# A change to a kernel

A Trainium2 kernel in raw Bass. Each change is traced through the code before it is run; then its result is given, and at the end why.

## The inputs

From the reference program:

~~~python
D_MODEL = 1024
BATCH = 1
SEQ = 256
DEPTH = 2
N_A = DEPTH // 2
N_B = DEPTH - N_A
GLA_HEADS = 4
GLA_QK = D_MODEL // 2
GLA_V = D_MODEL
GLA_HEAD_K = GLA_QK // GLA_HEADS
GLA_HEAD_V = GLA_V // GLA_HEADS
GATE_RANK = 16
GATE_TAU = 16.0
GLA_CHUNK = 64
GLA_IN = 2 * GLA_QK + 2 * GLA_V + GATE_RANK
SB_HEADS = 16
SB_HEAD_DIM = D_MODEL // SB_HEADS
BLOCK_Q = 128
D_FF = 4 * D_MODEL
DEEPNORM_ALPHA = (2.0 * DEPTH) ** 0.25
DEEPNORM_BETA = (8.0 * DEPTH) ** -0.25
LN_EPS = 1e-5
RMS_EPS = 1e-6
HEAD_DIM = 64
N_FOX_HEADS = D_MODEL // (2 * HEAD_DIM)
N_RET_HEADS = D_MODEL // (2 * HEAD_DIM)
FOX_WIDTH = N_FOX_HEADS * HEAD_DIM
RET_WIDTH = N_RET_HEADS * HEAD_DIM
MIX_WIDTH = FOX_WIDTH + RET_WIDTH
D_FF_2 = -(-8 * D_MODEL // (3 * 128)) * 128
CONV_WIDTH = 3
PLE_DIM = 256
Q_BLOCK = 128
RET_CHUNK = 128
ROPE_BASE = 10000.0
NORM_EPS = 1e-6
GN_EPS = 1e-5
IN_SIZES = (FOX_WIDTH, FOX_WIDTH, FOX_WIDTH, N_FOX_HEADS, RET_WIDTH, RET_WIDTH, RET_WIDTH, RET_WIDTH)
def setup_inputs(seed=0):
    out = dict(first_inputs(seed))
    for name, value in second_inputs(seed + 1).items():
        if name != "x":
            out[name + "_2"] = value
    return out
def setup_inputs(seed=0):
    import zlib
    import numpy as np
    out = dict(_drawn_inputs(seed))
    spreads = {}
    factors = {'gla_b_a': 4.48,
     'gla_norm_g': 8.0,
     'forget_bias_2': 25.52,
     'conv_b_2': 8.0,
     'ple_norm_w_2': 5.037}
    for name, (base, spread) in spreads.items():
        noise = np.random.default_rng([zlib.crc32(name.encode()), seed]).standard_normal(out[name].shape)
        drawn = base * np.exp(spread * noise) if base else spread * noise
        out[name] = __import__('jax').numpy.asarray(drawn.astype(out[name].dtype))
    for name, factor in factors.items():
        out[name] = (out[name] * factor).astype(out[name].dtype)
    return out
~~~

## The kernel

This version passes the check below. Parts that the changes do not touch are left out, as marked.

~~~python
import concourse.bass as bass
from concourse import mybir
from contextlib import ExitStack
import numpy as np
S = 256
D = 1024
NT = D // 128
FF = 4096
FF2 = 2816
DEPTH = 2
CW = 2048
N_UP = FF // 256
# ... lines 13 to 17 left out
GLA_H, SB_H, FOX_H, RET_H = 4, 16, 8, 8
# ... lines 19 to 27 left out
C_IN = [C_B2 + PER_B2 * n for n in range(DEPTH)]
# ... lines 29 to 33 left out
RAW, SPLIT = 6, 3
# ... lines 35 to 43 left out
def build_program(nc, xT, xtok, lnp, wstream, wa1, wa2, wf, fbias, pT, params, consts, decay, out):
# ... lines 45 to 47 left out
    with ctx:
        def sb(name, shape, dt=f32):
            return ctx.enter_context(nc.sbuf_tensor(name, shape, dt))
        def sem(name):
            return ctx.enter_context(nc.semaphore(name))
# ... lines 53 to 55 left out
        hT = sb("hT", [128, NT, S])
        xs = sb("xs", [128, NT, 2, S], f32r)
        xhi, xlo = xs[:, :, 0, :], xs[:, :, 1, :]
# ... lines 59 to 82 left out
        def par(name, i):
            return pv[:, PV[name] + i:PV[name] + i + 1]
        ident, blk, tri, neg = (const(n, 128) for n in ("ident", "blk", "tri", "neg"))
# ... lines 86 to 95 left out
        yf, sqf, qf, kf, gf, hf = (flat(t) for t in (y, sq, qT, kT, gT, hT))
# ... lines 97 to 106 left out
        acc = ctx.enter_context(nc.psum_tensor("acc", [128, NT, S], f32))
        ring = ctx.enter_context(nc.psum_tensor("ring", [128, 4, 512], f32))
        def bank(i):
            return ring[:, i, :]
        def acc_bank(i):
            return acc[:, 2 * i:2 * i + 2, :].rearrange("p t s -> p (t s)")
        def in_bank(j):
            return j if j < 4 else j % 2
        raw_in = [sem(f"raw_in{i}") for i in range(RAW)]
        hi_made, lo_made = sem("hi_made"), sem("lo_made")
        chunk_used = sem("chunk_used")
        gemm_free = sem("gemm_free")
        v_half = sem("v_half")
        const_in, wa1_in, par_in, dec_in, p_in = (sem(n) for n in ("const_in", "wa1_in", "par_in", "dec_in", "p_in"))
        x_in = [sem(f"x_in{q}") for q in range(4)]
        half_in, half_hi, half_lo = sem("half_in"), sem("half_hi"), sem("half_lo")
        zeros_made = sem("zeros_made")
        piece_in = [sem(f"piece_in{q}") for q in range(3)] + [raw_in[0]]
        piece_hi, piece_lo = sem("piece_hi"), sem("piece_lo")
        out_made, out_in = sem("out_made"), sem("out_in")
        acc_zero, acc_done, out_done = sem("acc_zero"), sem("acc_done"), sem("out_done")
        xh_made, x_made, h_made = sem("xh_made"), sem("x_made"), sem("h_made")
        y_made, mean_done, yc_made = sem("y_made"), sem("mean_done"), sem("yc_made")
        sq_made, var_done, rs_made = (sem(n) for n in ("sq_made", "var_done", "rs_made"))
        up_half, half_cross, half_sum, half_sq, half_hid = (sem("last_" + n) for n in ("up", "cross", "sum", "sq", "hi"))
        hid_cross, hid_sq, hid_hi, hid_lo = (sem(n) for n in ("hid_cross", "hid_sq", "hid_hi", "hid_lo"))
        a_cross, a_sum, g_cross, g_sum = (sem(n) for n in ("a_cross", "a_sum", "g_cross", "g_sum"))
        a_copied, conv_step, conv_made, gelu_made = (sem(n) for n in ("a_copied", "conv_step", "conv_made", "gelu_made"))
        prod_made, prod_hi, prod_lo = sem("prod_made"), sem("prod_hi"), sem("prod_lo")
        p_hi, p_lo, sig_made = sem("p_hi"), sem("p_lo"), sem("sig_made")
        wf_made, r_col_done, r_col_copied = sem("wf_made"), sem("r_col_done"), sem("r_col_copied")
        silu_made, sq_summed = sem("silu_made"), sem("sq_summed")
        z_scaled, gelu_scaled = sem("z_scaled"), sem("gelu_scaled")
        pick_made = sem("pick_made")
        proj_done = sem("proj_done")
# ... lines 142 to 147 stand in the diff
             "a1_done", "a1_copied", "gate_done", "ln", "cum", "exp", "kend", "dec", "attd", "attc", "attm",
             "ktd", "ktc", "ud", "st", "od", "sq", "var", "rs"))
        signs_made = sem("signs_made")
        s_z, s_abs, s_ln, s_sp, s_hi, s_L, s_lw, s_w, s_wm, s_o = (sem("sb_" + n) for n in ("z", "abs", "ln", "sp", "hi", "L", "lw", "w", "wm", "o"))
        wf_in = sem("wf_in")
        f_part, f_copied = sem("fox_part"), sem("fox_copied")
        f_log, f_logit, f_ln, f_cum, f_z, f_mx, f_e, f_p, f_td, f_tc, f_o = (
            sem("fox_" + n) for n in ("log", "logit", "lnf", "cum", "z", "mx", "e", "p", "td", "tc", "o"))
        r_swap, r_rdy, r_s, r_m, r_o, r_vs, r_vc, r_sq, r_var, r_rs = (
            sem("ret_" + n) for n in ("swap", "rdy", "s", "m", "o", "vs", "vc", "sq", "var", "rs"))
        def tok(t, half):
            return slice(t * D + half * 512, t * D + half * 512 + 512)
        def ln_bank(n, t, half):
# ... lines 161 to 166 stand in the diff
            return x[:, 4 * half:4 * half + 4, t * 128:t * 128 + 128]
        def piece(q):
            return slice(q * 512, q * 512 + 512)
        def half(i):
            return slice(i * 1024, i * 1024 + 1024)
        def gains(n):
            return kf if n == 2 else sqf
        def sb_bank(h):
            return acc_bank(2 + h % 2) if h // 2 % 2 else bank(2 + h % 2)
        class Own:
            def __init__(self, eng, s):
                self.eng, self.s, self.n = eng, s, 0
            def mark(self, ins):
                self.n += 1
                ins.then_inc(self.s, 1)
# ... lines 182 to 184 left out
            def sync(self, ins):
                self.need(self.mark(ins))
# ... lines 187 to 210 left out
        def split_hi(act, c, m=0, per=RAW):
# ... lines 212 to 216 left out
            act.copy(whi[:, c % SPLIT, :], raw[:, c % RAW, :]).then_inc(hi_made, 1)
        def split_lo(dve, c, m=0, per=RAW):
# ... lines 219 to 223 left out
            dve.tensor_tensor(wlo[:, c % SPLIT, :], raw[:, c % RAW, :], whi[:, c % SPLIT, :].bitcast(f32),
                              ALU.subtract).then_inc(lo_made, 1)
        @block.tensor
        def _(pe):
# ... lines 228 to 231 left out
            def gemm(c, b, x_need=None, m=0, between=None):
# ... lines 233 to 235 left out
                if x_need is not None:
                    for k in range(NT):
                        if k % 2 == 0:
                            pe.wait_ge(x_made, 4 * x_need + k // 2 + 1)
# ... lines 240 to 252 left out
            def rows_wide(c, b, second, ts=(0, 1), X=None, before_second_bank=None):
                wh, wl = whi[:, c % SPLIT, :], wlo[:, c % SPLIT, :]
                pe.wait_ge(lo_made, c + 1)
                for t in ts:
                    at = slice(t * 128, t * 128 + 128)
                    in_two = X is not None and t == 1 and second == 0
                    if X is not None:
                        pe.wait_ge(*((first_lo, 2) if in_two else (x_made, 4 * X + 2 * t + second + 1)))
                    if t and before_second_bank is not None:
                        pe.wait_ge(gemm_free, before_second_bank)
                    for i in range(4):
                        if in_two and i == 2:
                            pe.wait_ge(x_made, 4 * X + 3)
# ... lines 266 to 281 left out
            def first_gemm():
# ... lines 283 to 285 left out
                for q in range(4):
                    pe.wait_ge(*((piece_lo, q + 1) if q < 3 else (lo_made, 1)))
                    pe.wait_ge(x_made, q + 1)
                    for k in (2 * q, 2 * q + 1):
                        for t in range(2):
                            w = slice(k * 256 + t * 128, k * 256 + t * 128 + 128)
                            mm = three(bank(0)[:, t * 256:t * 256 + 256], whi[:, 0, w], wlo[:, 0, w], xhi[:, k, :],
                                       xlo[:, k, :], k == 0 and t == 0, k == NT - 1, skip_group_check=True)
                mm.then_inc(chunk_used, 1)
            def wide_gemm(c, b, x_need=None, mc=0, between=None, by_halves=False):
                pe.wait_ge(lo_made, mc + (c + 1))
                wh, wl = whi[:, c % SPLIT, :], wlo[:, c % SPLIT, :]
                order = ([(k, t) for k in range(NT) for t in range(2)] if x_need is not None else
                         [(k, t) for t in range(2) for k in range(NT)])
                for k, t in order:
                    if x_need is not None and k % 2 == 0 and t == 0:
                        pe.wait_ge(x_made, 4 * x_need + k // 2 + 1)
# ... lines 303 to 305 left out
                    pe.matmul(bank(b + t)[:, 0:256], wl[:, w], xhi[:, k, :], start=k == 0, stop=False,
                              skip_group_check=True)
                    mm = pe.matmul(bank(b + t), wh[:, w], xs[:, k, :, :].rearrange("p a s -> p (a s)"), start=False,
                                   stop=k == NT - 1, skip_group_check=True)
                    if by_halves and k == NT - 1 and t == 0:
                        mm.then_inc(up_half, 1)
                mm.then_inc(chunk_used, 1)
            def wide_half(c, X, t):
                at = slice(t * 128, t * 128 + 128)
# ... lines 315 to 317 left out
                for k in range(NT):
                    if t == 1 and k == 0:
                        pe.wait_ge(first_lo, {2: 1, 5: 3}[X])
                    elif k % 4 == (2 if t == 1 and k < 4 else 0):
                        pe.wait_ge(x_made, 4 * X + 2 * t + k // 4 + 1)
                    for f in range(2):
                        w, o = slice(k * 256 + f * 128, k * 256 + f * 128 + 128), two(bank(f))
                        pe.matmul(o[:, 0, at], wl[:, w], xhi[:, k, at], start=t == 0 and k == 0, stop=False,
                                  skip_group_check=True)
                        mm = pe.matmul(o[:, :, at], wh[:, w], xs[:, k, :, at], start=False, stop=k == NT - 1,
# ... lines 328 to 340 stand in the diff
                        mm = three(two(acc_bank(1))[:, f, at], wh[:, w], wl[:, w], xhi[:, k, at], xlo[:, k, at],
                                   t == 0 and k == 0 and f == 0, k == NT - 1, skip_group_check=True)
                if t == 1:
                    mm.then_inc(chunk_used, 1)
            def rows_half(n, c, t, half, l1, l2, first, last, ks=range(2)):
                o, wh, wl = ln_bank(n, t, half), whi[:, c % SPLIT, :], wlo[:, c % SPLIT, :]
                for k in range(2):
                    w = slice(k * D + half * 512, k * D + half * 512 + 512)
                    at = slice(t * 128, t * 128 + 128)
                    pe.matmul(o, l1[:, k, at], wh[:, w], start=first and k == 0, stop=False, skip_group_check=True)
                    pe.matmul(o, l1[:, k, at], wl[:, w], start=False, stop=False, skip_group_check=True)
                    mm = pe.matmul(o, l2[:, k, at], wh[:, w], start=False, stop=last and k == 1, skip_group_check=True)
                return mm
            def busy(o, n):
                for _ in range(n):
                    pe.matmul(o, ident, cosT, start=True, stop=True, skip_group_check=True)
            def turn(n, t, src):
                for half in range(2):
                    in_two = n < 3 and t == 1 and half == 0
                    pe.wait_ge(*((first_h, n + 1) if in_two else (ln_h, 4 * n + 2 * t + half + 1)))
                    for f in range(4):
                        if in_two and f == 2:
                            mm.then_inc(first_T, 1)
# ... lines 364 to 370 stand in the diff
                for half in range(2):
                    rows_half(n, ca, 0, half, *xa, False, False)
                yield
                for half in range(2):
                    rows_half(n, cb, 0, half, *xb, False, True).then_inc(ln_acc, 1)
                for half in range(2):
# ... lines 377 to 379 left out
                turn(n, 0, src)
# ... lines 381 to 383 left out
                turn(n, 1, src)
            def rows_end(n, c0, X, early):
                def x_of(j):
                    return xhi[:, 2 * j:2 * j + 2, :], xlo[:, 2 * j:2 * j + 2, :]
                pe.wait_ge(lo_made, c0 + 3)
                pe.wait_ge(x_made, 4 * X + 3)
# ... lines 390 to 392 left out
                pe.wait_ge(x_made, 4 * X + 4)
                for _ in end:
                    pass
            def rows_product(n, c0, X, before_second, early):
                for j in range(2):
                    pe.wait_ge(lo_made, c0 + j + 1)
                    pe.wait_ge(x_made, 4 * X + j + 1)
                    for t in range(2):
                        if j == 0 and t == 1:
                            before_second()
                        for half in range(2):
                            mm = rows_half(n, c0 + j, t, half, xhi[:, 2 * j:2 * j + 2, :], xlo[:, 2 * j:2 * j + 2, :],
# ... lines 405 to 421 left out
            def ple_projection(c, L):
                pe.wait_ge(lo_made, c + 1)
                pe.wait_ge(p_lo, L + 1)
                for j in range(4):
                    pe.wait_ge(y_made, 4 * (2 + 3 * L) + j + 1)
# ... lines 427 to 432 left out
            def product_by_rows(c0, X, before_high, after_first):
                for j in range(4):
                    c = c0 + j
                    pe.wait_ge(lo_made, c + 1)
                    pe.wait_ge(x_made, 4 * X + j + 1)
# ... lines 438 to 469 left out
            def mlp(n, x_need, last_src, early):
                c0, free, h0, m1 = C_MLP[n], FREE[f"mlp{n}"], N_UP * n, 2 * n + 1
                def hid(i):
                    return hhi[:, i % 3, :, :], hlo[:, i % 3, :, :]
                def step(i, m=0):
                    cu = c0 + 2 * i - 1
                    if i > 1:
                        pe.wait_ge(gemm_free, m * 6 + (free + i - 1))
                    wide_gemm(cu, 2 * (i % 2), mc=m * 12, by_halves=i == N_UP - 1)
                    if i == N_UP - 1:
                        return
                    pe.wait_ge(hid_lo, m * 6 + (h0 + i))
                    pe.wait_ge(lo_made, m * 12 + (cu + 2))
                    for t in range(2):
                        for half in range(2):
                            mm = rows_half(m1, cu + 1, t, half, *hid(i - 1), i == 1, False)
                    mm.then_inc(chunk_used, 1)
                wide_half(c0, x_need, 1)
                for i in range(1, 3):
                    step(i)
                with pe.Fori(0, (N_UP - 4) // 6) as m:
                    for i in range(3, 9):
                        step(i, m)
                step(N_UP - 1)
                pe.wait_ge(hid_lo, h0 + N_UP - 1)
                pe.wait_ge(lo_made, c0 + 2 * N_UP - 1)
                end = last_two(m1, (c0 + 2 * N_UP - 2, *hid(N_UP - 2)), (c0 + 2 * N_UP - 1, *hid(N_UP - 1)), last_src, early)
                next(end)
                pe.wait_ge(hid_lo, h0 + N_UP)
                pe.wait_ge(lo_made, c0 + 2 * N_UP)
                for _ in end:
                    pass
# ... lines 502 to 625 left out
            def sb_first_rows():
                rows_wide(C_SB_IN, 0, 0, (0,), 3)
                pe.wait_ge(x_made, 4 * 3 + 2)
# ... lines 629 to 638 left out
            def sb_sums(h):
                b = sb_bank(h)
                high, low = (sp_part(t, h) for t in (hhi, hlo))
# ... lines 642 to 649 left out
            def sb_values(p):
                if p >= 4:
                    pe.wait_ge(x_made, 4 * 4 + p // 2 - 1)
# ... lines 653 to 664 left out
            def out_rows(j, t):
                if t == 0:
                    pe.wait_ge(lo_made, C_SB_O + j + 1)
                    pe.wait_ge(x_made, 4 * 4 + j + 1)
                for half in range(2):
                    mm = rows_half(2, C_SB_O + j, t, half, xhi[:, 2 * j:2 * j + 2, :], xlo[:, 2 * j:2 * j + 2, :], j == 0, False)
# ... lines 671 to 681 left out
            sb_values(5)
            pe.wait_ge(s_w, 14)
            out_rows(0, 1)
            sb_values(6)
            sb_sums(14)
            sb_sums(15)
# ... lines 688 to 694 stand in the diff
                    if L == 0:
                        pe.wait_ge(wf_made, 1)
                    pe.wait_ge(y_made, 4 * 3 * L + 4)
                    by_fours(wf_sb[:, L, :, :]).then_inc(f_part, 1)
                def forget_fold():
                    pe.wait_ge(f_copied, L + 1)
                    pe.matmul(acc[0:FOX_H, 1, :], fold, a1_sb, start=True, stop=True,
                              skip_group_check=True).then_inc(f_log, 1)
                def scale_column():
                    pe.wait_ge(rs_made, 3 * L + 1)
                    for t in range(2):
                        mm = pe.matmul(acc[:, 4, t:t + 1], rs1[:, t * 128:t * 128 + 128], ident[:, 0:1],
                                       start=(t == 0), stop=True, skip_group_check=True)
                    mm.then_inc(r_col_done, 1)
                def fox_scores(p):
# ... lines 710 to 715 left out
                    for part in range(4):
                        for h in (2 * p, 2 * p + 1):
# ... lines 718 to 722 left out
                            elif part == 1:
                                pe.matmul(b[:, 128:384], q[:, 128:256], k, start=False, stop=False,
                                          skip_group_check=True)
                            elif part == 2:
# ... lines 727 to 731 left out
                def fox_turn(p):
                    for h in (2 * p, 2 * p + 1):
                        b, P = bank(2 + h % 2), sqf[:, (h % 2) * 384:(h % 2) * 384 + 384]
                        pe.wait_ge(f_p, FOX_H * L + h + 1)
                        pe.transpose(b[:, 0:128], P[:, 0:128], ident)
                        pe.transpose(b[:, 128:256], P[:, 128:256], ident)
                        pe.transpose(b[:, 256:384], P[:, 256:384], ident).then_inc(f_td, 1)
# ... lines 739 to 741 left out
                    pe.wait_ge(f_tc, FOX_H * L + 2 * p + 2)
                    value_pair(p, p * 128, sqf[:, 768:1152], sqf[:, 1152:1536]).then_inc(f_o, 2)
                for j in range(14):
                    if j >= 4:
                        if j not in (5, 11):
                            pe.wait_ge(gemm_free, FREE[f"in{L}"] + (j - 3 if j < 6 else j - 1))
# ... lines 748 to 754 stand in the diff
                        forget_logits()
                    if j == 1:
                        squares_sum(3 * L, acc[:, 7, :])
                        forget_fold()
                    if j == 3:
# ... lines 760 to 784 left out
                def variances():
                    for e in range(2):
                        pe.wait_ge(r_sq, 2 * L + e + 1)
                        pe.wait_ge(x_made, 4 * (X + 1) + e + 1)
                        pe.matmul(acc_bank(e), blk, yf[:, 1024 + e * 512:1536 + e * 512], start=True,
# ... lines 790 to 799 left out
            for t in range(NT):
                pe.wait_ge(sq_made, 4 * 6 + (t // 2 + 1 if t < 6 else t - 2))
                mm = pe.matmul(bank(0)[:, 0:S], ones, sq[:, t, :], start=(t == 0), stop=(t == NT - 1))
            mm.then_inc(var_done, 1)
        @block.scalar
        def _(act):
            own = Own(act, act_own)
            for q in range(4):
                act.dma_start(pair(hT, q), xT[:, 2 * q:2 * q + 2, :]).then_inc(x_in[q], 16)
            def x_high(X, src, waits):
                for j in range(4):
                    act.wait_ge(*waits(j))
                    act.copy(pair(xhi, j), src(j)).then_inc(xh_made, 1)
            def from_h(X):
                return lambda j: (h_made, H_OF[X] + j + 1)
            def squares(n, src, made, base, last=False):
                for j in range(4):
                    act.wait_ge(made, base + j + 1)
                    if last and j == 3:
                        for t in (6, 7):
                            act.activation(sq[:, t, :], src[:, t, :], ACT.Square).then_inc(sq_made, 1)
                    else:
                        act.activation(pair(sq, j), pair(src, j), ACT.Square).then_inc(sq_made, 1)
# ... lines 823 to 828 left out
            def layer_norm(n, X, last=False):
                def scale(t):
                    act.wait_ge(ln_mean, 2 * n + t + 1)
                    st = ln_st[:, t, :]
                    own.sync(act.activation(gf[:, 0:1024], yf[:, t * D:t * D + D], ACT.Square, bias=st[:, 2:3],
                                            accum_out=st[:, 3:4]))
                    own.sync(act.activation(st[:, 4:5], st[:, 3:4], ACT.Ln, bias=eps_col[LN_EPS], scale=1 / D))
# ... lines 836 to 845 stand in the diff
                    if in_two:
                        act.wait_ge(first_T, n + 1)
                        act.copy(x_part(xhi, 1, 0)[:, 0:2, :], four(turn_bank(n, 1, 0))[:, 0:2, :]).then_inc(first_hi, 1)
                    act.wait_ge(ln_T, 4 * n + 2 * t + half + 1)
                    b = four(acc_bank(1) if in_two else turn_bank(n, t, half))
                    k = slice(2 if in_two else 0, 4)
                    act.copy(x_part(xhi, t, half)[:, k, :], b[:, k, :]).then_inc(xh_made, 1)
                def keep(t, half):
                    act.wait_ge(x_made, 4 * X + 2 * t + half + 1)
                    return act.copy(x_part(hT, t, half), four(turn_bank(n, t, half)))
                def ahead_high(part):
# ... lines 857 to 861 left out
                    ins = act.copy(whi[:, c % SPLIT, cols], raw[:, c % RAW, cols])
                    if part:
                        ins.then_inc(hi_made, 1)
                scale(0)
                ahead_high(0)
                (high_weighted if last else high)(0, 0)
                (high_weighted if last else high)(0, 1)
                ahead_high(1)
                scale(1)
                if last:
                    act.wait_ge(ln_h, 4 * n + 2)
                    keep(0, 0)
                for half in range(2):
                    (high_weighted if last else high)(1, half)
# ... lines 876 to 882 stand in the diff
            def weighted_high(n, w, i0, j):
                act.wait_ge(y_made, 4 * n + j + 1)
                for t in (2 * j, 2 * j + 1):
                    ins = act.activation(xhi[:, t, :], hT[:, t, :], ACT.Copy, scale=par(w, i0 + t))
                ins.then_inc(xh_made, 1)
            def squares_of_h(n, last=False):
                squares(n, hT, y_made, 4 * n, last)
            def evacuate(c, n, dest, between, first_row, rows_done):
                for j in range(n):
                    split_hi(act, c + j + AHEAD)
                    row = j - first_row
                    if row in (1, 3):
                        b = j % 4 - 1
                        act.wait_ge(v_half, rows_done + row // 2 + 1)
                        act.copy(v_rows(0, row // 2), bank(b)).then_inc(gemm_free, 1)
                        act.wait_ge(chunk_used, c + j + 1)
                        act.copy(v_rows(1, row // 2), bank(b + 1)).then_inc(gemm_free, 1)
                    elif row not in (0, 2):
# ... lines 901 to 910 left out
            def mlp(n):
                c0, free, h0 = C_MLP[n], FREE[f"mlp{n}"], N_UP * n
                def crossed(c, i, m=0):
                    act.wait_ge(chunk_used, m * 12 + (c + 1))
                    act.copy(pair(qT, i % 3), cross_half(2 * (i % 2))).then_inc(hid_cross, 1)
                def high(i, m=0):
                    s = i % 3
                    act.wait_ge(hid_sq, m * 6 + (h0 + i + 1))
                    act.copy(hhi[:, s, :, :], pair(qT, s)).then_inc(hid_hi, 1)
                def step(i, m=0):
                    cu = c0 + 2 * i - 1
                    split_hi(act, cu + AHEAD, m, 12)
                    crossed(cu, i, m)
                    high(i, m)
                    split_hi(act, cu + 1 + AHEAD, m, 12)
                split_hi(act, c0 + AHEAD)
                crossed(c0, 0)
                high(0)
                for i in range(1, 3):
                    step(i)
                with act.Fori(0, (N_UP - 4) // 6) as m:
                    for i in range(3, 9):
                        step(i, m)
                i, cu = N_UP - 1, c0 + 2 * N_UP - 3
                s = i % 3
                split_hi(act, cu + AHEAD)
                def last_crossed(t):
                    act.wait_ge(*((chunk_used, cu + 1) if t else (up_half, n + 1)))
                    act.copy(qT[:, 2 * s + t, :], cross_half(2 * (i % 2))[:, t, :]).then_inc(hid_cross if t else half_cross, 1)
                def last_high(t):
                    act.wait_ge(*((hid_sq, h0 + i + 1) if t else (half_sq, n + 1)))
                    act.copy(hhi[:, s, t, :], qT[:, 2 * s + t, :]).then_inc(hid_hi if t else half_hid, 1)
                last_crossed(0)
                last_high(0)
                last_crossed(1)
                last_high(1)
                split_hi(act, cu + 1 + AHEAD)
            def ffn(L):
# ... lines 949 to 954 left out
                def a_crossed(c, i, m=0):
                    act.wait_ge(chunk_used, m * RAW + (c + 1))
                    act.copy(two(yf[:, 0:512]), cross_half(0)).then_inc(a_cross, 1)
                def g_crossed(c, i, m=0):
                    act.wait_ge(chunk_used, m * RAW + (c + 1))
                    act.copy(two(yf[:, 512:1024]), cross_half(2)).then_inc(g_cross, 1)
                def high(i, m=0):
                    s = i % 2
                    act.wait_ge(prod_made, m * 2 + (b + i + 1))
                    act.copy(hhi[:, s, :, :], two(gf[:, s * 512:s * 512 + 512])).then_inc(prod_hi, 1)
# ... lines 965 to 988 left out
            for q in range(4):
                act.wait_ge(x_in[q], 16)
                act.copy(pair(xhi, q), pair(hT, q)).then_inc(xh_made, 1)
                act.wait_ge(piece_in[q], 16)
                act.copy(whi[:, 0, piece(q)], raw[:, 0, piece(q)]).then_inc(piece_hi if q < 3 else hi_made, 1)
            for i in range(2):
                act.wait_ge(raw_in[1] if i else half_in, 16)
                act.copy(whi[:, 1, half(i)], raw[:, 1, half(i)]).then_inc(hi_made if i else half_hi, 1)
            for dst, src in ((pv[:, :], params), (wa2_sb, wa2), (fb_sb[:, :], fbias)):
                act.dma_start(dst, src).then_inc(par_in, 16)
            act.dma_start(cst[:, :], consts).then_inc(const_in, 16)
            def a1_copy():
                act.wait_ge(a1_done, 1)
                act.copy(a1_sb, acc[:, 0, :]).then_inc(a1_copied, 1)
                act.wait_ge(x_made, 4)
# ... lines 1004 to 1014 left out
            def gate_exp():
                act.wait_ge(g_cum, 2)
                act.activation(yf[:, 0:1024], yf[:, 0:1024], ACT.Exp, scale=1 / 16).then_inc(g_exp, 1)
                act.activation(sqf[:, 0:1024], yf[:, 1024:2048], ACT.Exp, scale=1 / 16).then_inc(g_exp, 1)
                act.activation(sqf[:, 1024:2048], yf[:, 1024:2048], ACT.Exp, scale=-1 / 16).then_inc(g_exp, 1)
# ... lines 1020 to 1023 left out
            def keys_copied():
                act.wait_ge(g_ktd, 1)
                own.mark(act.copy(yf[:, 0:512], acc_bank(0)))
                act.copy(yf[:, 512:1024], acc_bank(1)).then_inc(g_ktc, 1)
                for t in range(2):
                    act.wait_ge(g_attd, t + 1)
                    act.copy(sqf[:, 1024 + t * 512:1536 + t * 512], acc_bank(2 + t)).then_inc(g_attc, 1)
# ... lines 1031 to 1036 left out
            def high_of_o(h):
                act.wait_ge(h_made, H_OF[1] + h + 1)
                act.copy(pair(xhi, h), pair(y, h)).then_inc(xh_made, 1)
# ... lines 1040 to 1079 left out
            def sb_out_high(j):
# ... lines 1081 to 1083 left out
                act.copy(pair(xhi, j), pair(acc, j % 2)).then_inc(xh_made, 1)
# ... lines 1085 to 1115 left out
            for L in range(DEPTH):
                X = 6 + 4 * L
# ... lines 1118 to 1129 left out
                def p_high():
                    act.wait_ge(p_in, 16 * (L + 1))
                    act.copy(hhi[:, 2, :, :], two(gf[:, 1024:1536])).then_inc(p_hi, 1)
# ... lines 1133 to 1135 left out
                act.copy(r_col[:, :], acc[:, 4, 0:2]).then_inc(r_col_copied, 1)
# ... lines 1137 to 1144 left out
                def v_evacuate(j, part):
                    act.wait_ge(r_col_copied, L + 1)
                    act.wait_ge(gemm_free, FREE[f"in{L}"] + j - 1)
                    for t in range(2):
                        if t:
                            act.wait_ge(chunk_used, C_IN[L] + j + 1)
                        else:
                            act.wait_ge(v_half, 4 + 2 * L + part + 1)
                        act.activation(v_rows(t, part), bank(t), ACT.Copy, scale=r_col[:, t:t + 1]).then_inc(gemm_free, 1)
# ... lines 1154 to 1180 left out
                act.wait_ge(chunk_used, C_IN[L] + 14)
                for j in range(2):
                    act.wait_ge(f_o, FOX_H * L + 4 * j + 4)
                    act.copy(pair(xhi, j), pair(acc, j)).then_inc(xh_made, 1)
# ... lines 1185 to 1187 left out
                for j in range(2):
                    act.wait_ge(r_var, 2 * L + j + 1)
                    power(rs[:, j * 512:j * 512 + 512], acc_bank(j), 1 / 64, GN_EPS).then_inc(r_rs, 1)
                split_hi(act, C_OUT[L] + 1 + AHEAD)
                for j in range(2):
                    act.wait_ge(h_made, H_OF[X + 1] + j + 1)
                    act.copy(pair(xhi, 2 + j), pair(y, 2 + j)).then_inc(xh_made, 1)
# ... lines 1195 to 1223 left out
        def _(dve):
            own = Own(dve, dve_own)
            def x_low(X, src, js=range(4)):
                for j in js:
                    dve.wait_ge(xh_made, 4 * X + j + 1)
                    dve.tensor_tensor(pair(xlo, j), src(j), pair(xhi, j).bitcast(f32), ALU.subtract).then_inc(x_made, 1)
# ... lines 1230 to 1232 left out
            def layer_norm(n, X, last=False):
                dest = yf if last else hf
                def residual(t, half):
# ... lines 1236 to 1239 left out
                    return own.mark(dve.scalar_tensor_tensor(yf[:, tok(t, half)], hf[:, tok(t, half)], ALPHA,
                                                             ln_bank(n, t, half), ALU.mult, ALU.add,
                                                             accum_out=ln_st[:, t, half:half + 1]))
                def centre(t):
# ... lines 1244 to 1246 left out
                    return [own.mark(dve.scalar_tensor_tensor(hf[:, tok(t, half)], yf[:, tok(t, half)], st[:, 2:3],
                                                              gains(n)[:, half * 512:half * 512 + 512], ALU.add, ALU.mult))
                            for half in range(2)]
                def normed(t, half, centred):
# ... lines 1251 to 1253 left out
                    at = half * 512
                    if not last and t == 1 and half == 0:
                        dve.scalar_tensor_tensor(dest[:, D:D + 256], hf[:, D:D + 256], ln_st[:, 1, 4:5],
                                                 gains(n)[:, D:D + 256], ALU.mult, ALU.add).then_inc(first_h, 1)
                        at = 256
                    to = slice(t * D + at, t * D + half * 512 + 512)
# ... lines 1260 to 1273 stand in the diff
                        b = four(acc_bank(1) if in_two else turn_bank(n, t, half))
                        if in_two:
                            dve.wait_ge(first_hi, n + 1)
                            dve.tensor_tensor(x_part(xlo, 1, 0)[:, 0:2, :], four(turn_bank(n, 1, 0))[:, 0:2, :],
                                              x_part(xhi, 1, 0)[:, 0:2, :].bitcast(f32), ALU.subtract).then_inc(first_lo, 1)
                        k = slice(2 if in_two else 0, 4)
                        dve.wait_ge(xh_made, 4 * X + 2 * t + half + 1)
                        dve.tensor_tensor(x_part(xlo, t, half)[:, k, :], b[:, k, :],
                                          x_part(xhi, t, half)[:, k, :].bitcast(f32), ALU.subtract).then_inc(x_made, 1)
                if n == 0:
                    dve.wait_ge(xt_in, 16)
                dve.wait_ge(gb_in, 16 * (n + 1))
                residual(0, 0)
                own.need(residual(0, 1))
                c = centre(0)
# ... lines 1289 to 1300 stand in the diff
                    for t in (2 * j, 2 * j + 1):
                        ins = dve.scalar_tensor_tensor(xlo[:, t, :], hT[:, t, :], par(w, i0 + t),
                                                       xhi[:, t, :].bitcast(f32), ALU.mult, ALU.subtract)
                    ins.then_inc(x_made, 1)
            def sum_squares(n):
                dve.wait_ge(sq_made, 4 * n + 4)
# ... lines 1307 to 1309 left out
            def final_norm():
                for t in range(NT):
                    dve.wait_ge(y_made, 4 * 6 + t // 2 + 1)
                    n = own.mark(dve.tensor_scalar(kT[:, t, :], hT[:, t, :], par("fin_w", t), None, ALU.mult))
# ... lines 1314 to 1317 left out
            def mlp(n):
                c0, free, h0 = C_MLP[n], FREE[f"mlp{n}"], N_UP * n
                def hidden(i, m=0):
# ... lines 1321 to 1328 left out
                    dve.tensor_tensor(hlo[:, s, :, :], pair(qT, s), hhi[:, s, :, :].bitcast(f32),
                                      ALU.subtract).then_inc(hid_lo, 1)
# ... lines 1331 to 1353 left out
                def last_low(t):
                    dve.wait_ge(*((hid_sq, h0 + i + 1) if t else (half_sq, n + 1)))
                    dve.wait_ge(*((hid_hi, h0 + i + 1) if t else (half_hid, n + 1)))
                    ins = dve.tensor_tensor(hlo[:, s, t, :], qT[:, 2 * s + t, :], hhi[:, s, t, :].bitcast(f32),
                                            ALU.subtract)
                    if t:
                        ins.then_inc(hid_lo, 1)
# ... lines 1361 to 1377 left out
            def ffn(L):
# ... lines 1379 to 1381 left out
                def a_part(c, i, m=0):
                    s = i % 2
                    at, half = yf[:, 1024:1536], yf[:, 0:512]
                    dve.wait_ge(a_cross, m * 2 + (b + i + 1))
                    dve.tensor_tensor(two(at), main_half(0), two(half), ALU.add).then_inc(a_sum, 1)
                    dve.wait_ge(a_sum, m * 2 + (b + i + 1))
                    pad = qf[:, s * 516:s * 516 + 516].rearrange("p (t s) -> p t s", t=2)
                    dve.tensor_tensor(pad[:, :, 2:258], two(at), wide(rs1, 2), ALU.mult).then_inc(a_copied, 1)
                def conv(i, m=0):
                    s = i % 2
                    dve.wait_ge(a_copied, m * 2 + (b + i + 1))
                    for step in range(3):
                        for t in range(2):
                            o = kf[:, s * 512 + t * 256:s * 512 + t * 256 + 256]
                            at = s * 516 + t * 258 + 2 - step
                            tile = m * 4 + (2 * i + t)
                            w = pv[:, bass.ds(tile + (PV["conv_w"] + (3 * L + 2 - step) * FT), 1)]
                            if step == 0:
                                bias = pv[:, bass.ds(tile + (PV["conv_b"] + L * FT), 1)]
                                ins = dve.tensor_scalar(o, qf[:, at:at + 256], w, bias, ALU.mult, ALU.add)
                            else:
                                ins = dve.scalar_tensor_tensor(o, qf[:, at:at + 256], w, o, ALU.mult, ALU.add)
                        ins.then_inc(conv_step if step < 2 else conv_made, 1)
                        if step < 2:
                            dve.wait_ge(conv_step, m * 4 + (2 * (b + i) + step + 1))
                def g_total(i, m=0):
                    dve.wait_ge(g_cross, m * 2 + (b + i + 1))
                    dve.tensor_tensor(two(yf[:, 1536:2048]), main_half(2), two(yf[:, 512:1024]), ALU.add).then_inc(g_sum, 1)
                def gated(c, i, m=0):
# ... lines 1411 to 1418 left out
                    dve.tensor_tensor(gf[:, s * 512:s * 512 + 512], kf[:, 1024 + s * 512:1536 + s * 512],
                                      yf[:, 1536:2048], ALU.mult).then_inc(prod_made, 1)
                def low(i, m=0):
                    s = i % 2
                    dve.wait_ge(prod_made, m * 2 + (b + i + 1))
                    dve.wait_ge(prod_hi, m * 2 + (b + i + 1))
                    dve.tensor_tensor(hlo[:, s, :, :], two(gf[:, s * 512:s * 512 + 512]), hhi[:, s, :, :].bitcast(f32),
                                      ALU.subtract).then_inc(prod_lo, 1)
# ... lines 1427 to 1451 left out
            dve.memset(yf[:, 0:256], 0.0).then_inc(zeros_made, 1)
            for q in range(4):
                x_low(0, lambda j: pair(hT, j), [q])
                dve.wait_ge(*((piece_hi, q + 1) if q < 3 else (hi_made, 1)))
                dve.tensor_tensor(wlo[:, 0, piece(q)], raw[:, 0, piece(q)], whi[:, 0, piece(q)].bitcast(f32),
                                  ALU.subtract).then_inc(piece_lo if q < 3 else lo_made, 1)
            for i in range(2):
                dve.wait_ge(*((hi_made, 2) if i else (half_hi, 1)))
                dve.tensor_tensor(wlo[:, 1, half(i)], raw[:, 1, half(i)], whi[:, 1, half(i)].bitcast(f32),
                                  ALU.subtract).then_inc(lo_made if i else half_lo, 1)
# ... lines 1462 to 1473 left out
            for h in range(GLA_H):
                s = slice(h * 256, h * 256 + 256)
                last = dve.tensor_tensor_scan(b4[:, s], scanm, yf[:, s], 0.0, ALU.mult, ALU.add)
            last.then_inc(g_cum, 1)
            dve.wait_ge(g_cum, 1)
            b3 = b4.rearrange("p (a c) -> p a c", c=64)
            dve.tensor_tensor(yf[:, 0:1024].rearrange("p (a c) -> p a c", c=64), b3[:, :, 63:64].to_broadcast([128, 16, 64]),
                              b3, ALU.subtract).then_inc(g_cum, 1)
# ... lines 1482 to 1493 left out
            for L in range(DEPTH):
                w = pv[:, PV["attn_w"] + 8 * L:PV["attn_w"] + 8 * L + 8].unsqueeze(2).to_broadcast([128, NT, 32])
                ins = dve.tensor_tensor(wf_sb[:, L, :, :], wf_sb[:, L, :, :], w, ALU.mult)
            ins.then_inc(wf_made, 1)
            split_lo(dve, 7 + AHEAD)
            split_lo(dve, 8 + AHEAD)
            for n in range(3):
                dve.wait_ge(g_ud, max(n + 1, 2))
                for h in range(GLA_H):
                    u = acc_bank(2 * (n % 2) + h // 2)[:, (h % 2) * 256:(h % 2) * 256 + 256]
                    at = n * 1024 + h * 256
                    if n == 0:
                        ins = dve.tensor_copy(misc[:, at:at + 256], u)
                    else:
                        d = sqf[:, h * 256 + n * 64 + 63:h * 256 + n * 64 + 64]
                        ins = dve.scalar_tensor_tensor(misc[:, at:at + 256], misc[:, at - 1024:at - 768], d, u,
                                                       ALU.mult, ALU.add)
                ins.then_inc(g_st, 1)
# ... lines 1512 to 1516 left out
            for h in range(GLA_H):
                dve.wait_ge(g_rs, h + 1)
                own.sync(dve.tensor_tensor(pair(y, h), pair(acc, h), wide(rs[:, h * 256:h * 256 + 256], 2), ALU.mult))
                for e in range(2):
                    t = 2 * h + e
                    ins = dve.scalar_tensor_tensor(y[:, t, :], y[:, t, :], par("gla_g", e), gT[:, t, :],
                                                   ALU.mult, ALU.mult)
                ins.then_inc(h_made, 1)
# ... lines 1525 to 1531 left out
            dve.wait_ge(x_made, 8)
# ... lines 1533 to 1545 left out
            def sb_softplus(h):
                s, a = (h % 4) * 384, gf[:, (h % 5) * 384:(h % 5) * 384 + 384]
                dve.wait_ge(s_ln, h + 1)
                dve.scalar_tensor_tensor(yf[:, s:s + 384], sb_bank(h)[:, 0:384], 0.0, a, ALU.max, ALU.add).then_inc(s_sp, 1)
            def sb_low(h):
# ... lines 1551 to 1554 left out
                dve.tensor_tensor(sp_part(hlo, h), yf[:, s:s + 384], sp_part(hhi, h).bitcast(f32), ALU.subtract).then_inc(s_L, 1)
# ... lines 1556 to 1588 left out
            for L in range(DEPTH):
                X = 6 + 4 * L
# ... lines 1591 to 1614 left out
                for a in (0, 64):
                    ins = dve.scalar_tensor_tensor(cum_hl[a + 32:a + 32 + FOX_H, :], cum[:, 2, :], -1.0,
# ... lines 1617 to 1623 left out
                def centre_values():
# ... lines 1625 to 1628 left out
                    for t in range(2):
                        ins = dve.scalar_tensor_tensor(by_head[:, t], v_sum[:, t, :].unsqueeze(2).to_broadcast([128, RET_H, 64]),
# ... lines 1631 to 1733 left out
        def _(pool):
# ... lines 1735 to 1761 left out
            for L in range(DEPTH):
# ... lines 1763 to 1765 left out
                for a in (0, 32, 64, 96):
                    r = slice(a, a + FOX_H)
                    ins = pool.tensor_copy(pick[r, :, :], ident[r, r].unsqueeze(2).to_broadcast([FOX_H, FOX_H, 128]))
# ... lines 1769 to 1781 left out
def _stream(i):
    w = i["gla_w_in"][0]
    parts = [_cols(w[:, 0:1024]), _wide_cols(w[:, 1024:2048]), _cols(w[:, 2048:3072]), _rows(i["gla_w_o"][0])]
    def mlp(n):
        up, down = _cols(i["mlp_w_up"][n]), _rows(i["mlp_w_down"][n])
        parts.append(up[0:1])
        for s in range(1, N_UP):
            parts.extend([up[s:s + 1], down[s - 1:s]])
        parts.append(down[N_UP - 1:])
# ... lines 1791 to 1798 left out
        parts.extend((_wide_cols if p is fv or p is rv else _cols)(p) for p in (fq, fk, fv, rq, rk, rv, rg))
# ... lines 1800 to 1862 left out
~~~

## The check

Each version is built for the chip and then run in the instruction-level simulator with its race detector on. The run must end, and the outputs must be finite and agree with the reference within bounds. A version can fail by a data race, a semaphore race, a deadlock, NaN or inf, wrong values, a read of memory that it has not written, or a refusal by the build. The simulator fills memory that was never written with NaN and refuses most reads of bytes that still belong to an earlier tile.

## Change 1, to the kernel above

~~~diff
--- before.py
+++ after.py
@@ -142,6 +142,7 @@
         xt_in, gb_in = sem("xt_in"), sem("gb_in")
         first_h, first_T, first_hi, first_lo = (sem("first_" + n) for n in ("h", "T", "hi", "lo"))
         ln_acc, ln_mean, ln_rs, ln_h, ln_T = (sem("ln_" + n) for n in ("acc", "mean", "rs", "h", "T"))
+        tile_hi, tile_lo = sem("tile_hi"), sem("tile_lo")
         dve_own, act_own, pool_own = sem("dve_own"), sem("act_own"), sem("pool_own")
         (a1_done, a1_copied, gate_done, g_ln, g_cum, g_exp, g_kend, g_dec, g_attd, g_attc, g_attm, g_ktd, g_ktc,
          g_ud, g_st, g_od, g_sq, g_var, g_rs) = (sem("gla_" + n) for n in (
@@ -161,6 +162,9 @@
             return acc_bank(2 * t + half) if n % 2 else bank(2 * t + half)
         def turn_bank(n, t, half):
             return bank(2 * t + half) if n % 2 else acc_bank(2 * t + half)
+        def last_tile(t, half, f):
+            b = acc_bank(0) if (t, half) == (1, 0) and f >= 2 else turn_bank(3, t, half)
+            return b[:, f * 128:f * 128 + 128]
         def four(ap):
             return ap.rearrange("p (f s) -> p f s", f=4)
         def x_part(x, t, half):
@@ -328,13 +332,15 @@
                                        skip_group_check=True)
                 if t == 1:
                     mm.then_inc(chunk_used, 1)
-            def gemm_half(c, X, t):
+            def gemm_half(c, X, t, ks):
                 at = slice(t * 128, t * 128 + 128)
-                if t == 0:
+                if t == 0 and ks[0] == 0:
                     pe.wait_ge(lo_made, c + 1)
                 wh, wl = whi[:, c % SPLIT, :], wlo[:, c % SPLIT, :]
-                for k in range(NT):
-                    if k % 4 == 0:
+                for k in ks:
+                    if t == 1 and k == 0:
+                        pe.wait_ge(tile_lo, 1)
+                    elif k % 4 == (2 if t == 1 and k < 4 else 0):
                         pe.wait_ge(x_made, 4 * X + 2 * t + k // 4 + 1)
                     for f in range(2):
                         w = slice(k * 256 + f * 128, k * 256 + f * 128 + 128)
@@ -364,7 +370,7 @@
                             pe.wait_ge(ln_h, 4 * n + 2 * t + half + 1)
                         at = t * D + half * 512 + f * 128
                         to = acc_bank(1) if in_two and f >= 2 else turn_bank(n, t, half)
-                        mm = pe.transpose(to[:, f * 128:f * 128 + 128], src[:, at:at + 128], ident)
+                        mm = pe.transpose(last_tile(t, half, f) if n == 3 else to[:, f * 128:f * 128 + 128], src[:, at:at + 128], ident)
                     mm.then_inc(ln_T, 1)
             def last_two(n, a, b, src, early):
                 (ca, *xa), (cb, *xb) = a, b
@@ -688,7 +694,7 @@
             out_rows(1, 1)
             sb_values(7)
             rows_end(2, C_SB_O, 4, lambda: wide_half(C_MLP[1], 5, 0))
-            mlp(1, 5, yf, lambda: gemm_half(C_IN[0], 6, 0))
+            mlp(1, 5, yf, lambda: gemm_half(C_IN[0], 6, 0, range(4)))
             for L in range(DEPTH):
                 X = 6 + 4 * L
                 def forget_logits():
@@ -748,7 +754,8 @@
                     if j in (4, 5, 10, 11):
                         rows_wide(C_IN[L] + j, 0, j % 2, (0, 1), None, FREE[f"in{L}"] + {4: 2, 10: 10}[j] if j % 2 == 0 else None)
                     elif L == 0 and j == 0:
-                        gemm_half(C_IN[0], 6, 1)
+                        gemm_half(C_IN[0], 6, 0, range(4, 8))
+                        gemm_half(C_IN[0], 6, 1, range(8))
                     else:
                         gemm(C_IN[L] + j, in_bank(j), X if j == 0 else None)
                     if j == 0:
@@ -836,10 +843,11 @@
                     act.activation(st[:, 4:5], st[:, 4:5], ACT.Exp, scale=-0.5).then_inc(ln_rs, 1)
                 def high_weighted(t, half):
                     act.wait_ge(ln_T, 4 * n + 2 * t + half + 1)
-                    b = four(turn_bank(n, t, half))
                     for f in range(4):
-                        ins = act.activation(x_part(xhi, t, half)[:, f, :], b[:, f, :], ACT.Copy,
+                        ins = act.activation(x_part(xhi, t, half)[:, f, :], last_tile(t, half, f), ACT.Copy,
                                              scale=par("attn_w", 4 * half + f))
+                        if t == 1 and half == 0 and f == 1:
+                            ins.then_inc(tile_hi, 1)
                     ins.then_inc(xh_made, 1)
                 def high(t, half):
                     in_two = t == 1 and half == 0
@@ -876,7 +884,9 @@
                 if last:
                     act.wait_ge(ln_h, 4 * n + 4)
                     keep(0, 1)
-                    keep(1, 0).then_inc(y_made, 2)
+                    act.wait_ge(x_made, 4 * X + 3)
+                    act.copy(hT[:, 0:2, 128:256], four(turn_bank(n, 1, 0))[:, 0:2, :])
+                    act.copy(hT[:, 2:4, 128:256], four(acc_bank(0))[:, 2:4, :]).then_inc(y_made, 2)
                     keep(1, 1).then_inc(y_made, 2)
             def load_gb(n):
                 act.dma_start(gains(n), lnp[n]).then_inc(gb_in, 16)
@@ -1260,14 +1270,18 @@
                     dve.scalar_tensor_tensor(dest[:, to], hf[:, to], ln_st[:, t, 4:5],
                                              gains(n)[:, D + at:D + half * 512 + 512], ALU.mult,
                                              ALU.add).then_inc(ln_h, 1)
-                def low_weighted(t):
-                    for half in range(2):
-                        dve.wait_ge(xh_made, 4 * X + 2 * t + half + 1)
-                        b = four(turn_bank(n, t, half))
-                        for f in range(4):
-                            ins = dve.scalar_tensor_tensor(x_part(xlo, t, half)[:, f, :], b[:, f, :], par("attn_w", 4 * half + f),
-                                                           x_part(xhi, t, half)[:, f, :].bitcast(f32), ALU.mult, ALU.subtract)
-                        ins.then_inc(x_made, 1)
+                def low_weighted(t, half):
+                    in_two = t == 1 and half == 0
+                    for f in range(4):
+                        if in_two and f == 0:
+                            dve.wait_ge(tile_hi, 1)
+                        elif f == (2 if in_two else 0):
+                            dve.wait_ge(xh_made, 4 * X + 2 * t + half + 1)
+                        ins = dve.scalar_tensor_tensor(x_part(xlo, t, half)[:, f, :], last_tile(t, half, f), par("attn_w", 4 * half + f),
+                                                       x_part(xhi, t, half)[:, f, :].bitcast(f32), ALU.mult, ALU.subtract)
+                        if in_two and f == 1:
+                            ins.then_inc(tile_lo, 1)
+                    ins.then_inc(x_made, 1)
                 def low(t):
                     for half in range(2):
                         in_two = t == 1 and half == 0
@@ -1289,12 +1303,21 @@
                 normed(0, 0, c[0])
                 normed(0, 1, c[1])
                 residual(1, 0)
-                (low_weighted if last else low)(0)
+                if last:
+                    low_weighted(0, 0)
+                else:
+                    low(0)
                 own.need(residual(1, 1))
                 c = centre(1)
+                if last:
+                    low_weighted(0, 1)
                 normed(1, 0, c[0])
                 normed(1, 1, c[1])
-                (low_weighted if last else low)(1)
+                if last:
+                    low_weighted(1, 0)
+                    low_weighted(1, 1)
+                else:
+                    low(1)
             def weighted_low(X, w, i0, js=range(4)):
                 for j in js:
                     dve.wait_ge(xh_made, 4 * X + j + 1)
~~~

### Trace

1. The hunks in order.
 - Two new semaphores, `tile_hi` and `tile_lo`.
 - New helper `last_tile`: tiles f=2,3 of (t=1, half=0) go to `acc_bank(0)`, columns 256..511. All others stay in `turn_bank(3, t, half)` = `bank(2t+half)`.
 - `gemm_half` takes `ks` and has new waits. Its output stays in `acc_bank(1)`.
 - `turn` writes to `last_tile` when n is 3.
 - The early call covers t=0, k 0..3.
 - At L=0, j=0 the rest runs: t=0 k 4..7, then t=1 k 0..7.
 - `high_weighted` reads `last_tile` and increments `tile_hi` after f=1.
 - `keep(1, 0)` becomes a wait and two copies into hT.
 - `low_weighted` works per half, with `tile_lo` after f=1.
 - The DVE layer norm calls are reordered for `last`.

2. Semaphores. The printed declarations add up to about 145 names with the two new ones. The Trainium skill gives 256 per NeuronCore. The `last` path runs once, so each new semaphore receives one increment and each wait asks for 1. No other increment can meet those waits.

3. Is `acc_bank(0)` free when `turn(3, 1, src)` writes it? With n odd, `ln_bank(3, 0, 0)` is `acc_bank(0)`, read by `residual(0, 0)` on the DVE. For n=3 `in_two` is false, so the turn first waits `ln_h` >= 12+2+0+1 = 15. That is incremented by `normed(1, 0, ...)`, later in the DVE queue than `residual(0, 0)` and than `centre(0)`, which follows `own.need(residual(0, 1))`. The read is finished. The early GEMM writes only `acc_bank(1)`, a different bank.

4. Is `acc_bank(1)` free at the early GEMM, whose wait is now weaker? At t=0, k=0 the test `k % 4 == 0` gives `x_made` >= 24+0+0+1 = 25. `ln_bank(3, 0, 1)` is `acc_bank(1)`, read by `residual(0, 1)`. `low_weighted(0, 0)`, which makes 25, follows that residual's `own.need` and also `residual(1, 0)`. This closes the bank reuse.

5. The `gemm_half` waits by hand.
 - First call: k=0 waits `lo_made` and 25; k=1..3 use half 0, already covered.
 - Second call: `ks[0]` is 4, so no repeated `lo_made` wait; k=4 waits 26.
 - Third call, t=1: k=0 waits `tile_lo` >= 1, which covers tiles 0 and 1; k=2 waits 24+2+0+1 = 27; k=4 waits 28; k=6 compares 2 with 0 and waits nothing, already covered.
 
 Every operand tile is behind its producer.

6. Could the split lose accumulated data? The start flag is `t == 0 and k == 0 and f == 0`, true once, in the first call. The Trainium skill's PSUM page says such a first matmul clears the bits of its whole bank × quadrants, and later matmuls overwrite where a bit is clear and add where it is set. Between the calls the printed PE work is `turn(3, 1, src)`, into `bank(2)`, `acc_bank(0)` and `bank(3)`. Bits of `acc_bank(1)` are untouched, so k=4..7 add and the t=1 columns start by overwriting. The `chunk_used` increment remains in the last call.

7. Hi/lo handshake on (1,0). ACT waits `ln_T` 15, which is incremented after all four transposes of that half. It reads `bank(2)` for f=0,1 and increments `tile_hi`, then reads `acc_bank(0)` for f=2,3 and increments `xh_made` to 27. The DVE waits `tile_hi` before f=0, reading `bank(2)` while ACT is on `acc_bank(0)`. At f=2 it waits `xh_made` 27 and only then enters `acc_bank(0)`, while ACT goes on to `bank(3)`. PE at that time writes `bank(3)`, then `acc_bank(1)`. ACT enters `bank(3)` only behind `ln_T` 16. No two engines share a bank.

8. Does the moved `low_weighted(0, 1)` collide with ACT? It waits `xh_made` 26 and reads `bank(1)`. ACT then does `scale(1)` and `keep(0, 0)`, the latter on `bank(0)` after `x_made` 25. `keep(0, 1)` on `bank(1)` comes only after `x_made` 26. These are separated.

9. The new copies into hT. hf is `flat` of hT, so tiles 0..3 hold token block 0. ACT has already waited `ln_h` 16, which follows all `normed` reads of hf. The wait `x_made` >= 4*6+3 = 27 means the DVE finished with `bank(2)` and `acc_bank(0)`. The first copy takes `four(bank(2))[:, 0:2, :]` to tiles 0,1; the second takes `four(acc_bank(0))[:, 2:4, :]`, columns 256..511, to tiles 2,3. This matches where `turn` put them. The first copy has no increment, but the skill says the ScalarE queue is strict FIFO and the `y_made` increment is on the later copy. The total of `y_made` remains 4.

10. Does PE overwrite `acc_bank(0)` too soon? `forget_fold` writes `acc[0:FOX_H, 1, :]`, the very columns that `last_tile` uses. Ahead of it in the PE queue `forget_logits` waits `y_made` >= 4*3*0+4 = 4, reached only after both ACT copies and `keep(1, 1)`. The DVE read precedes `x_made` 27, on which PE also waited. The j=1 GEMM into `bank(1)` sits behind the same wait. Closed.

11. Deadlock. PE early waits 25, which needs `xh_made` 25, which needs `ln_T` 13 from `turn(3, 0)`, ahead of early if early sits in lines 381 to 383 between the two turns. Those lines are left out. `low_weighted(0, 1)` needs `xh_made` 26, hence `ln_T` 14, also from `turn(3, 0)`. ACT's `scale(1)` needs `ln_mean`, which `centre(1)` does not have to release after `low_weighted(0, 1)`: `centre(1)` comes first on the DVE. `normed(1, 0)` then needs `ln_rs`, from `scale(1)`, which waits on no later DVE step. PE's `turn(3, 1)` follows `ln_h` 15. ACT's `keep(0, 0)` needs `ln_h` 14 and `x_made` 25, both earlier. No cycle.

12. Same-engine order. `own.need(residual(1, 1))` still directly precedes `centre(1)`, and `normed` receives its `c[0]`, `c[1]` marks. The inserted `low_weighted(0, 1)` writes only xlo and makes no mark. For n<3, `low(0)` and `low(1)` stand where they stood.

13. Operands: ACT and DVE read fp32 PSUM, one PSUM tensor per DVE instruction, and write SBUF, which both may do. Each slice is 128 columns, in bounds.

14. Weighing: the riskiest new access is the parked pair of tiles in `acc_bank(0)`, between `residual(0, 0)` and `forget_fold`. It is closed by `ln_h` 15 on entry and by `pe.wait_ge(y_made, 4 * 3 * L + 4)` on exit. No fault follows from the printed lines, so the forecast is a pass.

Verdict before the run: it passes the check (chance of passing: 88 in 100).

### Result

The version passed the check.

## Why change 1 passed

A near version failed with a data race:

~~~text
PsumBankConflict: PSUM bank conflict (core 0): DVE READ(ring) and the earlier Activation READ(ring) both use PSUM bank 6, partitions 0-31, and nothing orders them: the earlier instruction is Activation instruction #352 and engine DVE is only synchronized with Activation instructions through #349.
Prior Instruction I-7183 : ACT Activation out=[dt.float32r@xs_set+1664:[[4096, 128], [1, 128]]] in=[dt.float32@ring_set+1408:[[2048, 128], [1, 128]], 0, dt.float32@pv_set+73:[[302, 128], [1, 1]], 0] func=ActivationFunctionType.Copy  update:S[xh_made]++1
[cut]
~~~

From that version to this one (the hunks that bear on the fault; one other is left out):

~~~diff
--- before.py
+++ after.py
@@ -163,4 +163,7 @@
         def turn_bank(n, t, half):
             return bank(2 * t + half) if n % 2 else acc_bank(2 * t + half)
+        def last_tile(t, half, f):
+            b = acc_bank(0) if (t, half) == (1, 0) and f >= 2 else turn_bank(3, t, half)
+            return b[:, f * 128:f * 128 + 128]
         def four(ap):
             return ap.rearrange("p (f s) -> p f s", f=4)
@@ -370,5 +371,5 @@
                         at = t * D + half * 512 + f * 128
                         to = acc_bank(1) if in_two and f >= 2 else turn_bank(n, t, half)
-                        mm = pe.transpose(to[:, f * 128:f * 128 + 128], src[:, at:at + 128], ident)
+                        mm = pe.transpose(last_tile(t, half, f) if n == 3 else to[:, f * 128:f * 128 + 128], src[:, at:at + 128], ident)
                     mm.then_inc(ln_T, 1)
             def last_two(n, a, b, src, early):
@@ -843,9 +844,8 @@
                 def high_weighted(t, half):
                     act.wait_ge(ln_T, 4 * n + 2 * t + half + 1)
-                    b = four(turn_bank(n, t, half))
                     for f in range(4):
-                        ins = act.activation(x_part(xhi, t, half)[:, f, :], b[:, f, :], ACT.Copy,
+                        ins = act.activation(x_part(xhi, t, half)[:, f, :], last_tile(t, half, f), ACT.Copy,
                                              scale=par("attn_w", 4 * half + f))
-                        if t == 1 and half == 0 and f < 3:
+                        if t == 1 and half == 0 and f == 1:
                             ins.then_inc(tile_hi, 1)
                     ins.then_inc(xh_made, 1)
@@ -885,5 +885,7 @@
                     act.wait_ge(ln_h, 4 * n + 4)
                     keep(0, 1)
-                    keep(1, 0).then_inc(y_made, 2)
+                    act.wait_ge(x_made, 4 * X + 3)
+                    act.copy(hT[:, 0:2, 128:256], four(turn_bank(n, 1, 0))[:, 0:2, :])
+                    act.copy(hT[:, 2:4, 128:256], four(acc_bank(0))[:, 2:4, :]).then_inc(y_made, 2)
                     keep(1, 1).then_inc(y_made, 2)
             def load_gb(n):
@@ -1270,14 +1272,13 @@
                                              ALU.add).then_inc(ln_h, 1)
                 def low_weighted(t, half):
-                    in_tiles = t == 1 and half == 0
-                    b = four(turn_bank(n, t, half))
+                    in_two = t == 1 and half == 0
                     for f in range(4):
-                        if in_tiles and f < 3:
-                            dve.wait_ge(tile_hi, f + 1)
-                        elif in_tiles or f == 0:
+                        if in_two and f == 0:
+                            dve.wait_ge(tile_hi, 1)
+                        elif f == (2 if in_two else 0):
                             dve.wait_ge(xh_made, 4 * X + 2 * t + half + 1)
-                        ins = dve.scalar_tensor_tensor(x_part(xlo, t, half)[:, f, :], b[:, f, :], par("attn_w", 4 * half + f),
+                        ins = dve.scalar_tensor_tensor(x_part(xlo, t, half)[:, f, :], last_tile(t, half, f), par("attn_w", 4 * half + f),
                                                        x_part(xhi, t, half)[:, f, :].bitcast(f32), ALU.mult, ALU.subtract)
-                        if in_tiles and f < 3:
+                        if in_two and f == 1:
                             ins.then_inc(tile_lo, 1)
                     ins.then_inc(x_made, 1)
~~~

The change lets the DVE work on the first tiles of block (1, 0) while ACT is still working on the last ones. That is where it could break: both engines read PSUM. The line that keeps it right is `b = acc_bank(0) if (t, half) == (1, 0) and f >= 2 else turn_bank(3, t, half)`. After `tile_hi` the DVE reads tiles 0 and 1 in `bank(2)`, while ACT reads tiles 2 and 3 in `acc_bank(0)`. The DVE enters that second bank only behind `xh_made`.

The near version kept all four tiles in `turn_bank(n, t, half)` and signalled `tile_hi` after each of the first three. Its message names a DVE read and an ACT read of PSUM bank 6. The ACT instruction reads `ring_set+1408`: 1408 = 2*512 + 384, tile f=3 of `bank(2)`, and it increments `xh_made`. ACT is #352 and the DVE had synchronized through #349. If the four activations are consecutive, #349 is f=0, so the DVE read is likely its f=0 read after `tile_hi` 1.

The rule, from the message and the PSUM skill page: two engines must not access one bank and quadrant at once, reads against reads included, even in disjoint columns.

On a chip. No chip run of this version is shown, and a pass in the simulator leaves that open.

The trace in hindsight. The forecast was right. Step 7 decided it: the DVE is on `bank(2)` while ACT is on `acc_bank(0)`, and "No two engines share a bank". The near version's message shows the conflict that this split removes. Steps 3, 9 and 10 close the parked tiles' entry, the readback into hT and the reuse by `forget_fold`. Step 4 closes `acc_bank(1)`, and step 6 the accumulation across the split GEMM.

Step 11 rested on left-out lines for where the early call sits between the two turns; the pass settles for the simulator that nothing deadlocks. Step 2's "about 145 names" holds: the printed declarations, with the two new ones, recount to 145.

To carry over. When a semaphore is moved earlier so that a second engine starts on part of a PSUM block, check which bank the first engine still reads, not only which columns. For accesses that share a quadrant, if the first engine goes on reading the block without waiting for the second, the hand-off must fall on a bank boundary.
